# A change to a kernel

A Trainium2 kernel in Tile. Each change is traced through the code before it is run; then its result is given, and at the end why.

## The inputs

From the reference program:

~~~python
D_MODEL = 1024
BATCH = 1
SEQ = 1024
DEPTH = 1
N_MIXERS = 2
FNET_GROUPS = 8
FNET_GROUP_DIM = D_MODEL // FNET_GROUPS
DIFF_HEADS = 8
DK = D_MODEL // (2 * DIFF_HEADS)
DV = 2 * DK
QK_WIDTH = DIFF_HEADS * 2 * DK
V_WIDTH = DIFF_HEADS * DV
Q_BLOCK = 128
ALIBI_MAX_BIAS = 8.0
D_FF = 2816
CONV_WIDTH = 3
LN_EPS = 1e-5
ALPHA = (2.0 * DEPTH) ** 0.25
BETA = (8.0 * DEPTH) ** -0.25
kernel_name = "hybrid_fnet_diffattn_encoder"
_drawn_inputs = setup_inputs
def setup_inputs(seed: int = 0) -> dict:
    key = jax.random.key(seed)
    keys = iter(jax.random.split(key, 64))
    def nrm(shape, scale):
        return jax.random.normal(next(keys), shape, jnp.float32) * scale
    def gain(n):
        return 1.0 + nrm((n,), 0.02)
    d = {}
    d["x"] = nrm((BATCH, SEQ, D_MODEL), 1.0)
    d["c"] = nrm((BATCH, D_MODEL), 1.0)
    def ada(prefix):
        d[prefix + "ada_w"] = nrm((D_MODEL, 6 * D_MODEL), 0.5 * D_MODEL ** -0.5)
        d[prefix + "ada_b"] = nrm((6 * D_MODEL,), 0.01)
    def ln(name):
        d[name + "_g"] = gain(D_MODEL)
        d[name + "_b"] = nrm((D_MODEL,), 0.01)
    def ffn(prefix):
        d[prefix + "ffn_w_up"] = nrm((D_MODEL, 2 * D_FF), BETA * D_MODEL ** -0.5)
        d[prefix + "ffn_conv_w"] = nrm((CONV_WIDTH, 2 * D_FF), CONV_WIDTH ** -0.5)
        d[prefix + "ffn_conv_b"] = nrm((2 * D_FF,), 0.01)
        d[prefix + "ffn_w_down"] = nrm((D_FF, D_MODEL), BETA * D_FF ** -0.5)
    ada("l0_")
    d["l0_fnet_w_out"] = nrm((D_MODEL, D_MODEL), BETA * D_MODEL ** -0.5)
    ln("l0_ln_mix")
    ffn("l0_")
    ln("l0_ln_ffn")
    ada("l1_")
    w_qk = nrm((D_MODEL, 2 * QK_WIDTH), D_MODEL ** -0.5)
    w_v = nrm((D_MODEL, V_WIDTH), BETA * D_MODEL ** -0.5)
    d["l1_attn_w_in"] = jnp.concatenate([w_qk, w_v], axis=1)
    d["l1_attn_lambda_q1"] = nrm((DK,), 0.1)
    d["l1_attn_lambda_k1"] = nrm((DK,), 0.1)
    d["l1_attn_lambda_q2"] = nrm((DK,), 0.1)
    d["l1_attn_lambda_k2"] = nrm((DK,), 0.1)
    d["l1_attn_subln_g"] = gain(DV)
    d["l1_attn_w_out"] = nrm((V_WIDTH, D_MODEL), BETA * V_WIDTH ** -0.5)
    ln("l1_ln_mix")
    ffn("l1_")
    ln("l1_ln_ffn")
    return d
def setup_inputs(seed=0):
    import zlib
    import numpy as np
    out = dict(_drawn_inputs(seed))
    spreads = {}
    factors = {'l0_ada_b': 8.0,
     'l0_ln_mix_g': 7.338,
     'l0_ln_mix_b': 14.852,
     'l0_ffn_conv_b': 64.0,
     'l0_ln_ffn_g': 8.004,
     'l0_ln_ffn_b': 16.336,
     'l0_ffn_w_up': 3.813,
     'l0_ffn_conv_w': 3.782,
     'l0_ffn_w_down': 3.751}
    for name, (base, spread) in spreads.items():
        noise = np.random.default_rng([zlib.crc32(name.encode()), seed]).standard_normal(out[name].shape)
        drawn = base * np.exp(spread * noise) if base else spread * noise
        out[name] = __import__('jax').numpy.asarray(drawn.astype(out[name].dtype))
    for name, factor in factors.items():
        out[name] = (out[name] * factor).astype(out[name].dtype)
    return out
~~~

## The kernel

This version passes the check below. Parts that the changes do not touch are left out, as marked.

~~~python
import math
from contextlib import ExitStack, nullcontext
import concourse.bass as bass
import concourse.tile as tile
from concourse import mybir
from concourse._compat import with_exitstack
F32 = mybir.dt.float32
F32R = mybir.dt.float32r
AF = mybir.ActivationFunctionType
ALU = mybir.AluOpType
MS = bass.MemoryType
S = 1024
D = 1024
F = 2816
NB = F // 128
KT = D // 128
ALPHA = 2.0 ** 0.25
EPS = 1e-5
HALF_DC = 0.5 * S / math.sqrt(S * 128.0)
ON_POOL = frozenset((
    "ve2",
))
IN_NAMES = (
# ... lines 24 to 27 left out
def encoder_layer(ctx: ExitStack, tc: tile.TileContext, I, out: bass.AP):
    nc = tc.nc
    act, dve, pool, pe, sp = nc.scalar, nc.vector, nc.gpsimd, nc.tensor, nc.sync
    cp = ctx.enter_context(tc.tile_pool(name="cp", bufs=1))
    sm = ctx.enter_context(tc.tile_pool(name="sm", bufs=6))
    big = ctx.enter_context(tc.tile_pool(name="big", bufs=1))
    dram = ctx.enter_context(tc.tile_pool(name="dram", bufs=1, space=MS.DRAM))
    def slot(i, shape, dt, name):
        return big.tile([128] + list(shape), dt, tag=f"s{i}", name=name)
    x1d = dram.tile([S, D], F32, name="x1d")
    gd = dram.tile([NB, 128, S], F32, name="gd")
    def split(hi, lo, src, eng=None):
        act.activation(hi, src, AF.Copy)
        (eng or dve).tensor_tensor(lo, src, hi, ALU.subtract)
    def E(name):
        return pool if name in ON_POOL else dve
    mhalf = cp.tile([128, 1], F32, name="mhalf")
    pool.memset(mhalf, -0.5)
    ccol = cp.tile([128, KT], F32, name="ccol")
    sp.dma_start(ccol, I["c"])
    pairs = ((0, 4), (2, 6), (1, 5), (3, 7))
    xt = [None] * 8
    stage_c1 = []
    def c1_load(n):
        while len(stage_c1) < n:
            i = len(stage_c1)
            r = slot(36 + i, [2, 512], F32, f"c1raw{i}")
            sp.dma_start(r, I["dft_seq"][i])
            stage_c1.append(r)
    for pr in pairs:
        for t in pr[::-1]:
            xt[t] = slot(t, [D], F32, f"x{t}")
            sp.dma_start(xt[t], I["x"][128 * t : 128 * t + 128, :])
    c1_load(3)
    sel = cp.tile([128, 4, 128], F32, tag="sel", name="sel")
    pool.memset(sel, 0.0)
    for i in range(4):
        pool.memset(sel[32 * i : 32 * i + 1, i, :], 1.0)
    ca = cp.tile([128, KT], F32, name="ca")
    act.activation(ca, ccol, AF.Silu)
    cb = cp.tile([128, KT, 32], F32, name="cb")
    dve.tensor_copy(cb, ca.unsqueeze(2).broadcast_to([128, KT, 32]))
    ps = ctx.enter_context(tc.tile_pool(name="ps", bufs=1, space=MS.PSUM))
    def bank(i, name, shape=(512,)):
        return ps.tile([128] + list(shape), F32, tag=f"b{i}", name=name)
    n_x = [5]
    def xbank(name):
        n_x[0] += 1
        return bank(n_x[0] % 8, name)
    mod_r = {}
    n_aw = [0]
    AW = {1: (31, 32, 33, 34, 35, 47), 2: (31, 32, 33, 44), 0: (31, 32, 33, 44), 3: (31, 32, 33, 44),
          4: (31, 32, 4, 5, 24, 31, 32, 4), 5: (42, 43)}
    def ada_load(sec, part=0, parts=1, rows=None):
        n = 1024 // parts
        abt = cp.tile([128, 256], F32, tag="abt", bufs=2, name=f"abt{sec}_{part}")
        sp.dma_start(abt[:, : n // 4], I["ada_b"][sec] if parts == 1 else I["ada_b2"][sec, part])
        loaded = abt, [], n // 4, f"{sec}_{part}"
        ada_rows(sec, loaded, rows or range(KT // parts), part, parts)
        return loaded
    def ada_rows(sec, loaded, rows, part=0, parts=1):
        n = 1024 // parts
        c0 = 1024 * sec + n * part
        for i in rows:
            sl = AW[sec]
            w = slot(sl[(i if sec in (4, 5) else n_aw[0]) % len(sl)], [parts, n], F32, f"aw{sec}_{part}_{i}")
            n_aw[0] += 1
            src = I["ada_w"][128 * parts * i : 128 * parts * (i + 1), c0 : c0 + n]
            sp.dma_start(w, src.rearrange("(k p) n -> p k n", p=128))
            loaded[1].extend(w[:, k, :] for k in range(parts))
    pms = {}
    adab = cp.tile([128, 6, 8], F32, name="adab")
    sp.dma_start(adab, I["ada_bc"].rearrange("s p k -> p s k"))
    def ada_mm(sec, loaded, bk=7, kts=range(KT)):
        abt, ws, q, nm = loaded
        if kts[0] == 0:
            pms[sec] = bank(bk, f"ada{nm}", (q,))
        pm = pms[sec]
        for kt in kts:
            for g in range(4):
                pe.matmul(pm[32 * g : 32 * g + 32, :], cb[:, kt, :], ws[kt][:, q * g : q * g + q],
                          start=(kt == 0), stop=(kt == KT - 1), tile_position=(0, 32 * g))
        if kts[-1] == KT - 1:
            if sec in (G1, G2):
                dve.tensor_tensor(abt[:, :q], pm, abt[:, :q], ALU.add)
            else:
                act.activation(abt[:, :q], pm, AF.Copy)
            mod_r[sec] = abt
    def ada_fin(sec, loaded, col, plus=0.0, c0=0):
        abt, ws, q, nm = loaded
        nb_ = q // 128
        pt = bank(7, f"adat{nm}", (nb_, 128))
        for b in range(nb_):
            pe.transpose(pt[:, b, :], abt[:, 128 * b : 128 * b + 128], ident)
        dst, src = col.rearrange("p (i b) -> p i b", b=nb_), pt.rearrange("p b (i r) -> p i b r", r=32)[:, :, :, 0]
        bias = adab[:, sec, c0 : c0 + 4 * nb_].rearrange("p (i b) -> p i b", b=nb_)
        dve.scalar_tensor_tensor(dst, src, plus, bias, ALU.add, ALU.add)
    def ada_col(sec, loaded, *col, **kw):
        ada_mm(sec, loaded)
        ada_fin(sec, loaded, *col, **kw)
    def row_bcast(sec, dst, get_bank, scale=1.0):
        for h in range(2):
            pb = get_bank(f"bc{sec}_{h}")
            for q in range(2):
                pe.matmul(pb[:, 256 * q : 256 * q + 256], sel[:, 2 * h + q, :], mod_r[sec], start=True, stop=True)
            act.activation(dst[:, 512 * h : 512 * h + 512], pb, AF.Copy, scale=scale)
    SH1, SC1, G1, SH2, SC2, G2 = range(6)
    ident = cp.tile([128, 128], F32, name="ident")
    sp.dma_start(ident, I["ident"])
    sc1 = cp.tile([128, 8], F32, name="sc1")
    for part in range(2):
        ada_col(SC1, ada_load(SC1, part, 2), sc1[:, 4 * part : 4 * part + 4], plus=1.0, c0=4 * part)
    sh1 = cp.tile([128, 8], F32, name="sh1")
    dch = slot(45, [512], F32, "dch")
    sp.dma_start(dch, I["dft_ch"])
    altc = cp.tile([128, 1], F32, name="altc")
    sp.dma_start(altc, I["alt"])
    nym = cp.tile([128, 8], F32, name="nym")
    sp.dma_start(nym, I["ny_mask"])
    plain = (0, 2)
    bw = {t: slot(9 + 2 * t, [512], F32, f"bw{t}") for t in plain}
    bh, bl = [], []
    for t in range(4):
        if t in plain:
            hl = slot(8 + 2 * t, [2, 512], F32R, f"bhl{t}")
            pr = ({512: hl[:, 0]}, {512: hl[:, 1]})
        else:
            pr = [slot(8 + 2 * t + i, [D], F32R, f"b{i}{t}") for i in range(2)]
            pr = [{c: v[:, c : c + 512] for c in (0, 512)} for v in pr]
        bh.append(pr[0])
        bl.append(pr[1])
    eh = [[slot(16 + 4 * t + 2 * q, [D], F32R, f"eh{q}{t}") for t in range(2)] for q in range(2)]
    el = [[slot(17 + 4 * t + 2 * q, [D], F32R, f"el{q}{t}") for t in range(2)] for q in range(2)]
    n_f = [2]
    def fold_split(name, a, b, op, h, l, cs):
        if h is None:
            E(f"f{name}_{cs.start}").tensor_tensor(l, a[:, cs], b[:, cs], op)
            return
        v = slot(39 + n_f[0] % 5, [512], F32, f"f{name}_{cs.start}")
        n_f[0] += 1
        E(f"f{name}_{cs.start}").tensor_tensor(v, a[:, cs], b[:, cs], op)
        split(h, l, v, E(f"l{name}_{cs.start}"))
    def c1_split(i):
        h = slot(25 + 2 * i, [2, 512], F32R, f"c1h{i}")
        l = slot(26 + 2 * i, [2, 512], F32R, f"c1l{i}")
        split(h, l, stage_c1[i], E(f"c1l{i}"))
        c1h.append(h)
        c1l.append(l)
    c1h, c1l = [], []
    early_dve = ExitStack()
    early_dve.enter_context(tc.manual_schedule(engines={mybir.EngineType.DVE}))
    rs_, nmu_ = {}, {}
    def stats(t, t4):
        ve = sm.tile([128, 2], F32, tag="ve2", bufs=4, name=f"vea{t}")
        mu = sm.tile([128, 2], F32, tag="mu2", bufs=4, name=f"mua{t}")
        if t in (0, 2):
            junk = slot(46, [D], F32, f"junk{t}")
            su = sm.tile([128, 2], F32, tag="su2", name=f"sua{t}")
            act.activation(junk, xt[t4], AF.Copy, accum_out=su[:, 0:1])
            dve.tensor_scalar(mu[:, 1:2], su[:, 0:1], -1.0 / D, None, ALU.mult)
            act.activation(junk, xt[t4], AF.Square, bias=mu[:, 1:2], accum_out=su[:, 1:2])
        todo = ((0, t),) if t in (0, 2) else ((1, t4), (0, t))
        for i, tt in todo:
            st = sm.tile([128, 2, 6], F32, tag="st", name=f"sta{tt}")
            for q in range(2):
                dve.bn_stats(st[:, q, :], xt[tt][:, 512 * q : 512 * q + 512])
            mv = sm.tile([128, 2], F32, tag="mv", name=f"mva{tt}")
            dve.bn_aggr(mv, st)
            dve.tensor_scalar(ve[:, i : i + 1], mv[:, 1:2], EPS, None, ALU.add)
            dve.tensor_scalar(mu[:, i : i + 1], mv[:, 0:1], -1.0, None, ALU.mult)
        if t in (0, 2):
            dve.tensor_scalar(ve[:, 1:2], su[:, 1:2], 1.0 / D, EPS, ALU.mult, ALU.add)
        rs = sm.tile([128, 2], F32, tag="rs2", bufs=4, name=f"rsa{t}")
        pool.tensor_tensor(rs, ve, mhalf.broadcast_to([128, 2]), ALU.pow)
        rs_[t], nmu_[t] = rs, mu
    def scaled(t, t4):
        rs = rs_[t]
        nb = sm.tile([128, 2], F32, tag="nb2", bufs=4, name=f"nba{t}")
        dve.tensor_tensor(nb, nmu_[t], rs, ALU.mult)
        act.activation(xt[t4], xt[t4], AF.Identity, scale=rs[:, 1:2], bias=nb[:, 1:2])
        act.activation(xt[t], xt[t], AF.Identity, scale=rs[:, 0:1], bias=nb[:, 0:1])
    def fold_b(t, c0):
        fold_split(f"b{t}", xt[t], xt[t + 4], ALU.subtract, bh[t].get(c0), bl[t].get(c0, bw.get(t)), slice(c0, c0 + 512))
    def fold_s(t, c0):
        cs = slice(c0, c0 + 512)
        E(f"s{t}_{c0}").tensor_tensor(xt[t][:, cs], xt[t][:, cs], xt[t + 4][:, cs], ALU.add)
    def fold_e(p, c0):
        cs = slice(c0, c0 + 512)
        for q, op in ((0, ALU.add), (1, ALU.subtract)):
            fold_split(f"e{q}{p}", xt[p], xt[p + 2], op, eh[q][p][:, cs], el[q][p][:, cs], cs)
    stats(0, 4)
    stats(2, 6)
    scaled(0, 4)
    stats(1, 5)
    scaled(2, 6)
    fold_b(0, 0)
    stats(3, 7)
    fold_b(2, 0)
    scaled(1, 5)
    fold_s(0, 0)
    fold_s(2, 0)
    scaled(3, 7)
    def first_part(v, a, b, op, h):
        v = slot(v, [512], F32, f"ff{v}")
        dve.tensor_tensor(v, a[:, 0:512], b[:, 0:512], op)
        act.activation(h, v, AF.Copy)
        return v
    def low_part(v, h, l):
        dve.tensor_tensor(l, v, h, ALU.subtract)
    def e_first(q, p, v):
        return first_part(v, xt[p], xt[p + 2], (ALU.add, ALU.subtract)[q], eh[q][p][:, 0:512])
    c1_split(0)
    v1 = first_part(39, xt[1], xt[5], ALU.subtract, bh[1][0])
    e00 = e_first(0, 0, 40)
    c1_split(1)
    e10 = e_first(1, 0, 41)
    low_part(v1, bh[1][0], bl[1][0])
    c1_split(2)
    low_part(e00, eh[0][0][:, 0:512], el[0][0][:, 0:512])
    v3 = first_part(42, xt[3], xt[7], ALU.subtract, bh[3][0])
    fold_s(1, 0)
    fold_s(3, 0)
    e01 = e_first(0, 1, 43)
    low_part(v3, bh[3][0], bl[3][0])
    low_part(e10, eh[1][0][:, 0:512], el[1][0][:, 0:512])
    e11 = e_first(1, 1, 39)
    low_part(e01, eh[0][1][:, 0:512], el[0][1][:, 0:512])
    low_part(e11, eh[1][1][:, 0:512], el[1][1][:, 0:512])
    early_dve.close()
    dch_hl = slot(24, [2, 512], F32R, "dch_hl")
    dch_h, dch_l = dch_hl[:, 0], dch_hl[:, 1]
    nyt = slot(48, [8, 128], F32R, "nyt")
    for t, t4 in pairs:
        fold_b(t, 512)
    for t, t4 in pairs:
        fold_s(t, 512)
    for p in (0, 1):
        fold_e(p, 512)
    split(dch_h, dch_l, dch, E("dchl"))
    pool.memset(nyt.bitcast(F32), 0.0)
    for r in (0, 32, 64):
        act.activation(nyt.rearrange("p a b -> p (a b)")[:, r : r + 904 : 129], altc.broadcast_to([128, 8]), AF.Copy)
    w_raw = {}
    w_slots = ((39, 43), (45, 46), (47, 35), (34, 6))
    def w_prep(gp):
        a = slot(w_slots[gp][0], [D], F32, f"wa{gp}")
        b = slot((38, 42)[gp % 2], [D], F32, f"wb{gp}")
        e = slot(w_slots[gp][1], [D], F32, f"we{gp}")
        sp.dma_start(a, I["w_ab"][0, :, gp, :])
        sp.dma_start(b, I["w_ab"][1, :, gp, :])
        pool.tensor_tensor(e, a, b, ALU.add)
        pool.tensor_tensor(a, a, b, ALU.subtract)
        w_raw[gp] = (e, a)
    g1 = slot(7, [D], F32, "g1")
    ada_mm(G1, ada_load(G1))
    for gp in range(4):
        w_prep(gp)
    P_t, Q_t = [None] * 4, [None] * 4
    zn = cp.tile([128, 128], F32R, name="zn")
    pool.memset(zn.bitcast(F32), 0.0)
    dcs = cp.tile([128, 8, 2], F32, name="dcs")
    u5 = cp.tile([128, 2, 8, 2], F32R, name="u5")
    pN = bank(6, "pN")
    n_o = [0]
    def hl3(ps_ap, hi_l, lo_l, hi_r, lo_r, first, last):
        pe.matmul(ps_ap, hi_l, hi_r, start=first, stop=False)
        pe.matmul(ps_ap, hi_l, lo_r, start=False, stop=False)
        pe.matmul(ps_ap, lo_l, hi_r, start=False, stop=last)
    def obank(name):
        n = n_o[0]
        n_o[0] += 1
        return bank((0, 1, 4, 2, 5, 3)[n] if n < 6 else (n - 6) % 4, name)
    def mm_odd(c):
        c0 = c // 4 * 512
        cs = slice(128 * c - c0, 128 * c - c0 + 128)
        po = obank(f"po{c}")
        for i, t in enumerate((0, 2, 1, 3)):
            if c0 not in bh[t]:
                pe.matmul(po, bw[t][:, cs], stage_c1[t // 2][:, t % 2, :], start=(i == 0), stop=(i == 3))
                continue
            hl3(po, bh[t][c0][:, cs], bl[t][c0][:, cs], c1h[t // 2][:, t % 2, :], c1l[t // 2][:, t % 2, :], i == 0, i == 3)
        return po
    def mm_even(c):
        cs = slice(128 * c, 128 * c + 128)
        pv = obank(f"pe{c}")
        for q in range(2):
            fs = slice(256 * q, 256 * q + 256)
            for t in range(2):
                hl3(pv[:, fs], eh[q][t][:, cs], el[q][t][:, cs], c1h[2][:, t, fs], c1l[2][:, t, fs], t == 0, t == 1)
        return pv
    def odd(u):
        return u.rearrange("p (h i r) -> p h i r", h=2, r=2)[:, :, :, 1]
    def even(u):
        return u.rearrange("p (h i r) -> p r h i", h=2, r=4)[:, 0:4:2]
    uv = {}
    LOOK = 2
    pos_ = {c: mm_odd(c) for c in range(LOOK)}
    for c in range(8):
        pv = mm_even(c)
        po = pos_.pop(c)
        uh = slot(2 * (c % 3), [1024], F32R, f"uh{c}")
        ul = slot(2 * (c % 3) + 1, [1024], F32R, f"ul{c}")
        po_v = po.rearrange("p (h i) -> p h i", h=2)
        pv_v = pv.rearrange("p (q h i) -> p q h i", q=2, h=2)
        sc = sc1[:, c : c + 1]
        act.activation(odd(uh), po_v, AF.Identity, scale=sc)
        dve.scalar_tensor_tensor(odd(ul), po_v, sc, odd(uh), ALU.mult, ALU.subtract)
        last_u = act.activation(even(uh), pv_v, AF.Identity, scale=sc)
        dve.scalar_tensor_tensor(even(ul), pv_v, sc, even(uh), ALU.mult, ALU.subtract)
        dve.tensor_scalar(dcs[:, c, :], pv[:, 0:256:128], sc, None, ALU.mult)
        uv[c] = (uh, ul)
        if c + LOOK < 8:
            pos_[c + LOOK] = mm_odd(c + LOOK)
        for k, u in enumerate((uh, ul)):
            pe.matmul(pN, nyt[:, c, :], u[:, 0:512], start=(c == 0 and k == 0), stop=(c == 7 and k == 1))
        if c % 2 == 0:
            continue
        gp = c // 2
        pp = bank(4, f"pp{gp}")
        pq = bank(5, f"pq{gp}")
        for dst, base, rng in ((pp, 0, slice(0, 512)), (pq, 256, slice(512, 1024))):
            for e in range(2):
                uh, ul = uv[2 * gp + e]
                ls = slice(base + 128 * e, base + 128 * e + 128)
                hl3(dst, dch_h[:, ls], dch_l[:, ls], uh[:, rng], ul[:, rng], e == 0, e == 1)
        P_t[gp] = slot(36 + gp, [2, 512], F32R, f"P{gp}")
        Q_t[gp] = slot(40 + gp, [2, 512], F32R, f"Q{gp}")
        split(P_t[gp][:, 0, :], P_t[gp][:, 1, :], pp)
        pool.memset(Q_t[gp][:, :, 0:1].bitcast(F32), 0.0)
        split(Q_t[gp][:, 0, 1:512], Q_t[gp][:, 1, 1:512], pq[:, 1:512])
        if c == 1:
            row_bcast(G1, g1, lambda n: bank(4 + int(n[-1]), n), 1.0 / ALPHA)
            for gp in range(4):
                for w in w_raw[gp]:
                    dve.tensor_tensor(w, w, g1, ALU.mult)
        if c == 1:
            ada_col(SH1, ada_load(SH1), sh1)
            shpm = cp.tile([128, 8, 2], F32, name="shpm")
            for k, sgn in ((0, 1.0), (1, -1.0)):
                dve.tensor_scalar(shpm[:, :, k], sh1, sgn * HALF_DC, None, ALU.mult)
        if c == 3:
            sh2 = cp.tile([128, 8], F32, name="sh2")
            ada_col(SH2, ada_load(SH2), sh2)
    alt = cp.tile([128, 128], F32R, name="alt")
    act.activation(alt, altc.broadcast_to([128, 128]), AF.Copy)
    W = {}
    for gp in range(4):
        for k, w in enumerate(w_raw[gp]):
            h = slot(8 + 4 * gp + 2 * k, [D], F32R, f"wh{gp}_{k}")
            l = slot(9 + 4 * gp + 2 * k, [D], F32R, f"wl{gp}_{k}")
            with tc.issue_after(last_u.ins) if gp >= 2 else nullcontext():
                split(h, l, w)
            W[gp, k] = (h, l)
    zt = slot(34, [2, 4, 128], F32R, "zt")
    pool.memset(zt.bitcast(F32), 0.0)
    wr = slot(6, [D], F32, "wnr")
    pool.memset(wr, 0.0)
    for r in (0, 32, 64):
        wr_ins = sp.dma_start(wr[r : r + 8, :], I["w_ny"])
    sc2 = cp.tile([128, 8], F32, name="sc2")
    with tc.issue_after(wr_ins.ins):
        l_sc2 = ada_load(SC2, rows=range(0, 5))
    dve.tensor_tensor(wr, wr, g1, ALU.mult)
    wn = slot(45, [D], F32R, "wn")
    act.activation(wn, wr, AF.Copy)
    dve.tensor_tensor(wn[32:40], wr[32:40], wn[32:40], ALU.subtract)
    dve.tensor_tensor(dcs, dcs, shpm, ALU.add)
    split(u5[:, 0], u5[:, 1], dcs)
    p5 = bank(4, "p5", (4, 2))
    for e in range(2):
        ls = slice(128 * e, 128 * e + 128)
        hl3(p5, dch_h[:, ls], dch_l[:, ls], u5[:, 0, e::2, :], u5[:, 1, e::2, :], e == 0, e == 1)
    split(zt[:, 0, :, 0], zt[:, 1, :, 0], p5[:, :, 1])
    for gp in range(4):
        split(P_t[gp][:, 0, 0:1], P_t[gp][:, 1, 0:1], p5[:, gp, 0:1])
    p8 = bank(5, "p8", (8, 2))
    for k in range(2):
        pe.matmul(p8, alt, u5[:, k], start=(k == 0), stop=(k == 1))
    nyk = slot(44, [512], F32R, "nyk")
    act.activation(nyk[:, 1:512], pN[:, 1:512], AF.Copy)
    dve.tensor_tensor(nyk[64:72, 1:512], pN[64:72, 1:512], nyk[64:72, 1:512], ALU.subtract)
    for k, dst in ((0, nyk[:, 0:1]), (1, zn[:, 0:1])):
        n5 = cp.tile([128, 1], F32, name=f"n5_{k}")
        n5j = cp.tile([128, 8], F32, name=f"n5j_{k}")
        dve.scalar_tensor_tensor(n5j, p8[:, :, k], 1.0, nym, ALU.mult, ALU.mult, accum_out=n5)
        act.activation(dst, n5, AF.Copy)
        dve.tensor_tensor(dst[64:72], n5[64:72], dst[64:72], ALU.subtract)
    mixg = slot(47, [D], F32, "mixg")
    sp.dma_start(mixg, I["mix_g"])
    mixb = slot(46, [D], F32, "mixb")
    sp.dma_start(mixb, I["mix_b"])
    h2t = []
    def inv_std(ss, name, eps=EPS):
        ve = sm.tile([128, 1], F32, tag="ve", name=f"ve_{name}")
        dve.tensor_scalar(ve, ss, 1.0 / D, eps, ALU.mult, ALU.add)
        rs = sm.tile([128, 1], F32, tag="rs", name=f"rs_{name}")
        pool.tensor_tensor(rs, ve, mhalf, ALU.pow)
        return rs
    TILES = (1, 2, 0, 3)
    mix, hs_ = {}, {}
    def mix_mm(n_t, h, between=None):
        t = TILES[n_t]
        ts_ = slice(128 * t, 128 * t + 128)
        if h == 0:
            xr = []
            for m, src in ((0, I["x"]), (1, I["xm"])):
                v = slot(25 + (2 * n_t + m) % 3, [D], F32, f"xr{t}_{m}")
                sp.dma_start(v, src[ts_, :])
                xr.append(v)
            s_ = [slot((30, 33, 28, 29)[(2 * n_t + m) % 4], [D], F32, f"s{t}_{m}") for m in range(2)]
            mix[n_t] = xr, s_, [sm.tile([128, 2], F32, tag=f"sum{m}", name=f"sum{t}_{m}") for m in range(2)], {}
        hs = slice(512 * h, 512 * h + 512)
        pa = bank((4 * n_t + 2 * h) % 6, f"A{t}_{h}")
        pb = bank((4 * n_t + 2 * h + 1) % 6, f"B{t}_{h}")
        mix[n_t][3][h] = pa, pb
        def a_mm(gp):
            hl3(pa, P_t[gp][:, 0, ts_], P_t[gp][:, 1, ts_], W[gp, 0][0][:, hs], W[gp, 0][1][:, hs], gp == 0, False)
        def b_mm(gp):
            hl3(pb, Q_t[gp][:, 0, ts_], Q_t[gp][:, 1, ts_], W[gp, 1][0][:, hs], W[gp, 1][1][:, hs],
                gp == 0, gp == 3 and t > 0)
        if (n_t, h) == (3, 1):
            for gp in range(4):
                a_mm(gp)
                b_mm(gp)
            pe.matmul(pa, nyk[:, ts_], wn[:, hs], start=False, stop=True)
            return
        for gp in range(4):
            a_mm(gp)
        if between:
            between()
        for gp in range(4):
            b_mm(gp)
        pe.matmul(pa, nyk[:, ts_], wn[:, hs], start=False, stop=True)
        if t == 0:
            for gp in range(4):
                hl3(pb, zt[:, 0, gp, :], zt[:, 1, gp, :], W[gp, 0][0][:, hs], W[gp, 0][1][:, hs], False, False)
            pe.matmul(pb, zn, wn[:, hs], start=False, stop=True)
    def mix_ev(n_t, h):
        xr, s_, sums, banks = mix[n_t]
        pa, pb = banks[h]
        hs = slice(512 * h, 512 * h + 512)
        for m in range(2):
            dve.tensor_tensor(xr[m][:, hs], xr[m][:, hs], pa, ALU.add)
        for m in range(2):
            dve.scalar_tensor_tensor(s_[m][:, hs], pb, (-1.0, 1.0)[m], xr[m][:, hs], ALU.mult, ALU.add,
                                     accum_out=sums[m][:, h : h + 1])
    def mix_norm(n_t):
        t = TILES[n_t]
        xr, s_, sums, _ = mix[n_t]
        for m in range(2):
            nm = f"m{t}_{m}"
            x1 = s_[m]
            nmu = sm.tile([128, 1], F32, tag="nmu", name=f"nmu{nm}")
            dve.tensor_scalar(nmu, sums[m][:, 0:1], sums[m][:, 1:2], -1.0 / D, ALU.add, ALU.mult)
            ss = sm.tile([128, 1], F32, tag="ss", name=f"ss{nm}")
            act.activation(xr[m], x1, AF.Square, bias=nmu, accum_out=ss)
            rs = inv_std(ss, nm, EPS / ALPHA**2)
            sx = sm.tile([128, 1], F32, tag="sx", name=f"sx{nm}")
            dve.scalar_tensor_tensor(x1, x1, nmu, mixg, ALU.add, ALU.mult)
            dve.scalar_tensor_tensor(x1, x1, rs, mixb, ALU.mult, ALU.add, accum_out=sx)
            sp.dma_start(x1d[512 * m + 128 * t : 512 * m + 128 * t + 128, :], x1)
            nmu2 = sm.tile([128, 1], F32, tag="nmu2", name=f"nmv{nm}")
            dve.tensor_scalar(nmu2, sx, -1.0 / D, None, ALU.mult)
            hh = slot((35, (48, 48, 34, 34)[n_t])[m], [D], F32, f"h{nm}")
            ss2 = sm.tile([128, 1], F32, tag="ss2", name=f"st{nm}")
            act.activation(hh, x1, AF.Square, bias=nmu2, accum_out=ss2)
            rs2 = inv_std(ss2, "h" + nm)
            nb = sm.tile([128, 1], F32, tag="nb", name=f"nb{nm}")
            pool.tensor_tensor(nb, nmu2, rs2, ALU.mult)
            if n_t < 3 or m:
                pool.tensor_scalar(hh, x1, rs2, nb, ALU.mult, ALU.add)
            else:
                act.activation(hh, x1, AF.Identity, scale=rs2, bias=nb)
            hs_[n_t, m] = hh
    def mix_tr(n_t, m, qs=(0, 1)):
        t = TILES[n_t]
        ts_ = slice(128 * t, 128 * t + 128)
        hh, nm = hs_[n_t, m], f"m{t}_{m}"
        for q in qs:
            pt = bank(6 + q, f"tr{nm}_{q}", (4, 128))
            for b in range(4):
                k = 4 * q + b
                pe.transpose(pt[:, b, :], hh[:, 128 * k : 128 * k + 128], ident)
            for b in range(4):
                k = 4 * q + b
                if m == 0:
                    parts = [(h2t[k][:, ts_], pt[:, b, :])]
                elif t == 0:
                    parts = [(h2t[k][:, 512:513], pt[:, b, 0:1]), (h2t[k][:, 897:1024][:, ::-1], pt[:, b, 1:128])]
                else:
                    parts = [(h2t[k][:, 897 - 128 * t : 1025 - 128 * t][:, ::-1], pt[:, b, :])]
                for dst, src in parts:
                    if n_t < 2 or (n_t == 2 and m == 0) or b % 2:
                        act.activation(dst, src, AF.Identity, scale=sc2[:, k : k + 1], bias=sh2[:, k : k + 1])
                    else:
                        dve.tensor_scalar(dst, src, sc2[:, k : k + 1], sh2[:, k : k + 1], ALU.mult, ALU.add)
    raws = {}
    def up_load(j):
        sl = {0: (24, 27), 1: (40, 41), 3: (0, 30)}.get(j, (27, 30) if j % 2 else (28, 29))
        raws[j] = []
        for q in range(2):
            r = slot(sl[q], [4, 256], F32, f"wu{j}_{q}")
            sp.dma_start(r, I["w_up"][j, q])
            raws[j].append(r)
    def plain_w(j, slots, vs=(0, 1)):
        res = {}
        for kh in range(2):
            for v in vs:
                o = slot(slots[2 * kh + v], [2, 4, 128], F32R, f"a{j}_{kh}{v}")
                src = raws[j][kh][:, :, 128 * v : 128 * v + 128]
                act.activation(o[:, 0], src, AF.Copy)
                E(f"a{j}").tensor_tensor(o[:, 1], src, o[:, 0], ALU.subtract)
                for q in range(4):
                    res[4 * kh + q, v] = (o[:, 0, q, :], o[:, 1, q, :])
        return res
    def ends(a):
        return a.rearrange("p (a b) -> p a b", b=128)[:, 0::7]
    GRP = (lambda a: a[:, 128:384], lambda a: a[:, 641:897], ends, lambda a: a[:, 384:642])
    front = ExitStack()
    front.enter_context(tc.manual_schedule(engines={mybir.EngineType.PE}))
    l_g2 = []
    def g2_part(k0, k1):
        if k0 < 0:
            l_g2.append(ada_load(G2, rows=range(0, k1)))
            return
        ada_mm(G2, l_g2[0], bk=2, kts=range(k0, k1))
        if k1 < KT:
            ada_rows(G2, l_g2[0], range(k1, 2 * k1 - k0))
    def sc2_part(k0, k1):
        ada_mm(SC2, l_sc2, kts=range(k0, k1))
        if k1 < KT:
            ada_rows(SC2, l_sc2, range(k1, KT))
# ... lines 560 to 583 left out
    B = {(kh, ph): [h2t[4 * kh + q][:, 512 * ph : 512 * ph + 512] for q in range(4)] for kh in range(2) for ph in range(2)}
# ... lines 585 to 587 left out
    def h_split(gi):
        parts = (slice(0, 128), slice(897, 1024)) if gi == 2 else ((128, 384), (641, 897), None, (384, 642))[gi]
        for g in parts if gi == 2 else (slice(*parts),):
            for k in range(KT):
                split(Hh[k][:, g], Hl[k][:, g], h2t[k][:, g], dve)
# ... lines 593 to 598 left out
    def quarter(kh, ph):
        r = slice(512 * ph, 512 * ph + 512)
        return [Hh[4 * kh + q][:, r] for q in range(4)], [Hl[4 * kh + q][:, r] for q in range(4)]
    for kh in range(2):
        ops[f"B{kh + 1}1"], ops[f"B{kh + 1}2"] = quarter(kh, 0), quarter(kh, 1)
    def t_op(name, n, pieces):
        hi, lo = [], []
        for i in range(2):
            h = slot(T_slots[16 + 4 * n + 2 * i], [2, 512], F32R, f"T{name}h{i}")
            l = slot(T_slots[17 + 4 * n + 2 * i], [2, 512], F32R, f"T{name}l{i}")
            for q in range(2):
                split(h[:, q, :], l[:, q, :], pieces[2 * i + q])
                hi.append(h[:, q, :])
                lo.append(l[:, q, :])
        ops[name] = (hi, lo)
    def comb(name, x, y, op, sl):
        out_ = []
        for i in range(2):
            v = slot(sl + i, [2, 512], F32, f"{name}_{i}") if sl is not None else None
            for q in range(2):
                o = x[2 * i + q] if v is None else v[:, q, :]
                E(name).tensor_tensor(o, x[2 * i + q], y[2 * i + q], op)
                out_.append(o)
        return out_
    cw = cp.tile([128, NB, 2, 4], F32, name="cw")
    sp.dma_start(cw, I["cw"])
    def plain_mm(acc, w, v, g):
        for k in range(KT):
            hl3(acc, *w[k, v], g(Hh[k]), g(Hl[k]), k == 0, k == KT - 1)
    def gated(j, u_v, u_g):
        gate_out(j, u_g, gate_conv(j, u_v, u_g))
    def gate_conv(j, u_v, u_g, tts=None, vs=(0, 1)):
        tv = []
        for v in vs:
            u = (u_v, u_g)[v]
            tt = slot(tts[v] if tts else 3 + (2 * j + v) % 3, [S], F32, f"t{j}_{v}")
            w = cw[:, j, v, :]
            act.activation(tt, u, AF.Identity, scale=w[:, 1:2], bias=w[:, 3:4])
            dve.scalar_tensor_tensor(tt[:, 1:S], u[:, 0 : S - 1], w[:, 0:1], tt[:, 1:S], ALU.mult, ALU.add)
            dve.scalar_tensor_tensor(tt[:, 0 : S - 1], u[:, 1:S], w[:, 2:3], tt[:, 0 : S - 1], ALU.mult, ALU.add)
            tv.append(tt)
        return tv
    def gate_out(j, u_g, tv):
        act.activation(tv[1], tv[1], AF.Gelu)
        gg = u_g
        dve.scalar_tensor_tensor(gg[:, 0:512], tv[0][:, 0:512], -1.0, tv[1][:, 0:512], ALU.mult, ALU.mult)
        dve.tensor_tensor(gg[:, 512:513], tv[0][:, 512:513], tv[1][:, 512:513], ALU.mult)
        dve.tensor_tensor(gg[:, 513:1024][:, ::-1], tv[0][:, 513:1024], tv[1][:, 513:1024], ALU.mult)
        pool.dma_start(gd[j], gg)
# ... lines 648 to 650 left out
    def first_mm(j, gi):
        g = GRP[gi]
        for v in range(2):
            dst = g(uf[j][v])
            acc = bank((4, 5, 0, 1, 3)[n_f1[0] % 5], f"x{j}_{gi}{v}", tuple(dst.shape[1:]))
            n_f1[0] += 1
            plain_mm(acc, first_w[j], v, g)
            act.activation(dst, acc, AF.Copy)
# ... lines 659 to 679 left out
    def t3_split(qs):
        for q in qs:
            split(ops["T3"][0][q], ops["T3"][1][q], B[0, 1][q])
    def minus(x):
        for v in x:
            act.activation(v, v, AF.Copy, scale=-1.0)
    def add_to(x, y):
        for q in range(4):
            pool.dma_start(x[q], y[q], accum_op=ALU.add)
# ... lines 689 to 699 left out
    for j in range(2, NB):
# ... lines 701 to 707 left out
        def sums12():
            dve.tensor_tensor(S1, A21, A22, ALU.add)
            dve.tensor_tensor(S2, S1, A11, ALU.subtract)
        def sums34():
            dve.tensor_tensor(S3, A11, A21, ALU.subtract)
            dve.tensor_tensor(S4, A12, S2, ALU.subtract)
# ... lines 714 to 718 left out
        def a_split(upto):
            while len(o_of) < min(upto, 7):
                n = len(o_of)
                o = slot(A_first.get(j, A_slots)[n], [2, 4, 128], F32R, f"a{j}_{n}")
                split(o[:, 0], o[:, 1], a_of[n])
                o_of.append(o)
# ... lines 725 to 776 left out
        if j == 2:
            front.close()
        gated(j, uv_, ug_)
    NK = NB // 2
    PAIRS = [(k, min(2, NK - k)) for k in range(0, NK, 2)]
    NP = len(PAIRS)
# ... lines 783 to 787 left out
    def w_load(kh, nh, i, slots=None):
        k, n = PAIRS[i]
        w = slot((slots or bq[kh, nh])[i], [n, 512], F32, f"wd{kh}{nh}_{k}{'r' if slots else ''}")
        r0 = 128 * (NK * kh + k)
        sp.dma_start(w, I["w_down"][r0 : r0 + 128 * n, 512 * nh : 512 * nh + 512].rearrange("(k p) n -> p k n", p=128))
        Bq[kh, nh, i] = w
    def g_load(mh, kh, i, dst=None):
        k, n = PAIRS[i]
        n_g[0] += dst is None
        g = dst if dst is not None else slot((33, 34, 47, 48)[n_g[0] % 4 - 1], [n, 512], F32, f"gr{n_g[0]}")
        k0 = NK * kh + k
        sp.dma_start(g, gd[k0 : k0 + n, :, 512 * mh : 512 * mh + 512].rearrange("k p c -> p k c"))
        return g
    def sub(eng, d, x, y):
        eng.tensor_tensor(d, x, y, ALU.subtract)
        return d
    def block(i, of, name):
        return slot(bq[of][i], [PAIRS[i][1], 512], F32, f"{name}{i}")
    W_OF = {1: (0, 0), 2: (1, 0), 5: (0, 1), 6: (1, 1)}
    def load_w(p, i):
        if p in W_OF:
            w_load(*W_OF[p], i)
    def load_g(p, i):
        if p == 1:
            raw_g[p, i] = g_load(0, 0, i)
        elif p == 2:
            raw_g[p, i] = g_load(0, 1, i, block(i, (1, 1), "gA12_"))
        elif p == 5:
            Sg[i] = g_load(1, 0, i, block(i, (1, 0), "Sg"))
            raw_g[p, i] = g_load(1, 1, i)
        elif p == 7:
            raw_g[p, i] = g_load(0, 0, i)
        elif p == 4:
            raw_g[p, i] = g_load(1, 1, i, block(i, (1, 0), "gA22_"))
    ADDED = {6: (0, 0), 3: (0, 1), 7: (1, 0)}
    def add_block(p, i):
        if p not in ADDED:
            return
        mh, kh = ADDED[p]
        k, n = PAIRS[i]
        k0 = NK * kh + k
        pool.dma_start(raw_g[p, i] if p == 7 else Sg[i],
                       gd[k0 : k0 + n, :, 512 * mh : 512 * mh + 512].rearrange("k p c -> p k c"), accum_op=ALU.add)
    def comb_w(p, i):
        B = {(kh, nh): Bq.get((kh, nh, i)) for kh in range(2) for nh in range(2)}
# ... lines 833 to 843 left out
    def add_w(p, i):
        if p == 7:
            pool.dma_start(Bq[0, 0, i], Bq[0, 1, i], accum_op=ALU.add)
        elif p == 4:
            k, n = PAIRS[i]
            r0 = 128 * (NK + k)
            pool.dma_start(Bq[0, 1, i], I["w_down"][r0 : r0 + 128 * n, 0:512].rearrange("(k p) n -> p k n", p=128),
                           accum_op=ALU.add)
    def comb_g(p, i):
        r = raw_g.pop((p, i), None)
        if p == 5:
            dve.tensor_tensor(Sg[i], Sg[i], r, ALU.add)
        return Sg[i] if p in (5, 6, 3) else r
    fin = bq[0, 0] + bq[1, 1]
    n_op = [0]
    def operands(p, i, ab):
# ... lines 860 to 863 left out
        for side in range(2):
# ... lines 865 to 869 left out
            if single:
                hl = slot((25, 26)[side], [2, 512], F32R, f"d{p}_{side}s{i}")
                h, l = hl[:, 0:1], hl[:, 1:2]
            else:
                h = slot(h_s, [PAIRS[i][1], 512], F32R, f"d{p}_{side}h{i}")
# ... lines 875 to 878 left out
    L, R = slice(0, 512), slice(512, 1024)
    C = [[slot(c, [D], F32, f"C{hf}_{m}") for m, c in enumerate(sl)] for hf, sl in enumerate(((0, 1, 4, 5), (2, 6, 7, 3)))]
    xr = {}
    def xu_load(q, h):
        v = slot((35, 44)[q], [2, 512], F32, f"xu{q}_{h}")
        sp.dma_start(v, x1d[256 * q : 256 * q + 256, 512 * h : 512 * h + 512].rearrange("(m p) n -> p m n", p=128))
        for m in range(2):
            xr[0, 2 * q + m, h] = v[:, m, :]
    def x_load(half, m):
        xr[half, m] = slot((35, 44, 47, 48)[m], [D], F32, f"xf{half}_{m}")
        r0 = 512 * half + 128 * m
        sp.dma_start(xr[half, m], x1d[r0 : r0 + 128, :])
    def store(half, m):
        r0 = 512 * half + 128 * m
        (pool, sp)[half].dma_start(out[r0 : r0 + 128, :], C[half][m])
    def evac(p, m, x):
# ... lines 895 to 910 left out
        else:
# ... lines 912 to 914 left out
            rs = sm.tile([128, 1], F32, tag="rs", name=f"rs{nm}")
            if m in sq_rows:
                dve.tensor_tensor(t, x[0], g2[:, L], ALU.mult)
                dve.scalar_tensor_tensor(c1[:, L], t, 1.0, c1[:, L], ALU.mult, ALU.add, accum_out=st[:, 0:1])
                nmu = sm.tile([128, 1], F32, tag="nmu", name=f"nmu{nm}")
                dve.tensor_scalar(nmu, st[:, 0:1], st[:, 1:2], -1.0 / D, ALU.add, ALU.mult)
                ss = sm.tile([128, 1], F32, tag="ss", name=f"ss{nm}")
                junk = cp.tile([128, D], mybir.dt.bfloat16, tag="sel", name=f"junk{nm}")
                act.activation(junk, c1, AF.Square, bias=nmu, accum_out=ss)
                ve = sm.tile([128, 1], F32, tag="ve", name=f"ve{nm}")
                dve.tensor_scalar(ve, ss, 1.0 / D, EPS, ALU.mult, ALU.add)
                pool.tensor_tensor(rs, ve, mhalf, ALU.pow)
            else:
# ... lines 928 to 931 left out
                mv = sm.tile([128, 2], F32, tag="mv", name=f"mv{nm}")
                dve.bn_aggr(mv, st)
                ve = sm.tile([128, 1], F32, tag="ve", name=f"ve{nm}")
                dve.tensor_scalar(ve, mv[:, 1:2], EPS, None, ALU.add)
                pool.tensor_tensor(rs, ve, mhalf, ALU.pow)
                nmu = sm.tile([128, 1], F32, tag="nmu", name=f"nmu{nm}")
# ... lines 938 to 940 left out
            if nd < D:
                nb = sm.tile([128, 1], F32, tag="nb", name=f"nb{nm}")
# ... lines 943 to 951 left out
    def x_parts(m):
        return 2 if m in (3,) else 1
    sums = [cp.tile([128, 2], F32, name=f"sumu{m}") for m in range(4)]
    def upper_half(m, h):
        c0, hs = C[0][m][:, 512 * h : 512 * h + 512], slice(512 * h, 512 * h + 512)
        E(f"uh{h}").tensor_tensor(c0, c0, g2[:, hs], ALU.mult)
        dve.scalar_tensor_tensor(c0, xr[0, m, h], ALPHA, c0, ALU.mult, ALU.add, accum_out=sums[m][:, h : h + 1])
    def upper(m):
        nmu = sm.tile([128, 1], F32, tag="nmu", name=f"nmufu{m}")
        dve.tensor_scalar(nmu, sums[m][:, 0:1], sums[m][:, 1:2], -1.0 / D, ALU.add, ALU.mult)
        normed(0, m, nmu)
    def normed(half, m, nmu):
        c, nm = C[half][m], f"fn{half}{m}"
        ss = sm.tile([128, 1], F32, tag="ss", name=f"ss{nm}")
        junk = cp.tile([128, D], mybir.dt.bfloat16, tag="sel", name=f"junk{nm}")
        act.activation(junk, c, AF.Square, bias=nmu, accum_out=ss)
        rs = inv_std(ss, nm)
        nb = sm.tile([128, 1], F32, tag="nb", name=f"nb{nm}")
        E(f"unb{m}").tensor_tensor(nb, nmu, rs, ALU.mult)
        act.activation(c, c, AF.Identity, scale=rs, bias=nb)
        E(f"ug{m}").tensor_tensor(c, c, ffg, ALU.mult)
        E(f"ub{m}").tensor_tensor(c, c, ffb, ALU.add)
        store(half, m)
    st1 = []
    def lower(m):
# ... lines 977 to 981 left out
        if m in sq_rows:
            st = sm.tile([128, 2], F32, tag=f"stl{m}", bufs=1, name=f"stl{m}")
# ... lines 984 to 987 left out
        st = sm.tile([128, D // n, 6], F32, tag=f"stl{m}", bufs=1, name=f"stl{m}")
# ... lines 989 to 994 left out
    TAIL = {3: 2, 7: 2, 4: 4}
    acc, late = None, []
    XL = {(7, 5): (1, 0), (4, 0): (1, 1), (4, 1): (1, 2), (4, 2): (1, 3)}
    UL = {(2, 5): (0, 0), (5, 0): (1, 0), (3, 1): (0, 1), (3, 2): (1, 1)}
# ... lines 999 to 1067 left out
    def cs(k, f):
        return f(2.0 * np.pi * ((n * k[None, :]) % S) / S) * scale
# ... lines 1070 to 1077 left out
    s0 = cs(k0, np.sin)
# ... lines 1079 to 1102 left out
def _order():
    return list(range(513)) + list(range(1023, 512, -1))
def arrange(i):
    import numpy as np
    def rows(v):
        return np.ascontiguousarray(np.broadcast_to(v, (128, v.shape[0])))
# ... lines 1109 to 1136 left out
def kernel(**inputs):
# ... lines 1138 to 1143 left out
    aps = {
        k: nc.dram_tensor(f"in_{k}_dram", a.shape, mybir.dt.from_np(a.dtype), kind="ExternalInput").ap()
        for k, a in arrays.items()
    }
    out = nc.dram_tensor("out_0_dram", (S, D), F32, kind="ExternalOutput").ap()
# ... lines 1149 to 1153 left out
~~~

## The check

Each version is built for the chip and then run in the instruction-level simulator with its race detector on. The run must end, and the outputs must be finite and agree with the reference within bounds. A version can fail by a data race, a semaphore race, a deadlock, NaN or inf, wrong values, a read of memory that it has not written, or a refusal by the build. The simulator fills memory that was never written with NaN and refuses most reads of bytes that still belong to an earlier tile. Tile gives a tile its slot at its first write; tiles of one tag take their slots in the order in which the code first writes them, while other ready work may be reordered; a deadlock over slots is found when the kernel is built.

## Change 1, to the kernel above

~~~diff
--- before.py
+++ after.py
@@ -253,16 +253,9 @@
     e11 = e_first(1, 1, 39)
     low_part(e01, eh[0][1][:, 0:512], el[0][1][:, 0:512])
     low_part(e11, eh[1][1][:, 0:512], el[1][1][:, 0:512])
-    early_dve.close()
     dch_hl = slot(24, [2, 512], F32R, "dch_hl")
     dch_h, dch_l = dch_hl[:, 0], dch_hl[:, 1]
     nyt = slot(48, [8, 128], F32R, "nyt")
-    for t, t4 in pairs:
-        fold_b(t, 512)
-    for t, t4 in pairs:
-        fold_s(t, 512)
-    for p in (0, 1):
-        fold_e(p, 512)
     split(dch_h, dch_l, dch, E("dchl"))
     pool.memset(nyt.bitcast(F32), 0.0)
     for r in (0, 32, 64):
@@ -336,6 +329,17 @@
         dve.scalar_tensor_tensor(even(ul), pv_v, sc, even(uh), ALU.mult, ALU.subtract)
         dve.tensor_scalar(dcs[:, c, :], pv[:, 0:256:128], sc, None, ALU.mult)
         uv[c] = (uh, ul)
+        if c == 0:
+            fold_b(0, 512)
+            fold_b(2, 512)
+        if c == 1:
+            early_dve.close()
+            fold_b(1, 512)
+            fold_b(3, 512)
+            for t, t4 in pairs:
+                fold_s(t, 512)
+            for p in (0, 1):
+                fold_e(p, 512)
         if c + LOOK < 8:
             pos_[c + LOOK] = mm_odd(c + LOOK)
         for k, u in enumerate((uh, ul)):
~~~

### Trace

1. Hunks, in order.
- Hunk 1 removes `early_dve.close()` after the last `low_part`, and the three loops that call `fold_b(t, 512)`, `fold_s(t, 512)` and `fold_e(p, 512)`. Touched: tiles `x0`..`x7` (tags s0..s7), the staging tiles at `39 + n_f[0] % 5` (s39..s43), `bhl0`, `bhl2` and `b01`..`b13` (s8..s15), `eh`/`el` (s16..s23), `bw0` and `bw2` (s9, s13).
- Hunk 2 puts the same calls into the loop over `c`, after `uv[c] = (uh, ul)`. At c == 0: `fold_b(0, 512)` and `fold_b(2, 512)`. At c == 1: `early_dve.close()`, then `fold_b(1, 512)`, `fold_b(3, 512)`, four `fold_s`, two `fold_e`. No explicit semaphores, banks or shapes change. The manual DVE schedule now spans everything from its opening up to its close at c == 1.

2. Are the columns 512..1023 of the split operands written before their first read in code? `mm_odd(c)` has `c0 = c // 4 * 512`, so c = 0..3 read only the low half. `pos_` starts with c = 0 and 1; `mm_odd(2)` is written at c == 0, `mm_odd(3)` at c == 1 and `mm_odd(4)` at c == 2. `mm_even(c)` reads `eh[q][t][:, 128c : 128c+128]`, so the upper half first matters at c == 4. All the moved writes come at c <= 1, so the data dependency alone is met. This is evidently the purpose of the move.

3. Do the staging slots keep their numbers? `n_f = [2]`. The earlier calls `fold_b(0, 0)` and `fold_b(2, 0)` have `bh[t].get(0)` equal to None for t in `plain`, and return before `n_f` advances. So the moved calls use: fb0_512 s41, fb2_512 s42, fb1_512 s43, fb3_512 s39, then the two `fold_e` calls s40, s41, s42, s43. The numbers are the same as before, but the code position relative to other users of those tags has changed.

4. Who else uses s0..s7 between the old position and the new one? The loop at c == 0 has
`uh = slot(2 * (c % 3), [1024], F32R, f"uh{c}")` and
`ul = slot(2 * (c % 3) + 1, [1024], F32R, f"ul{c}")`,
so `uh0` is in s0 and `ul0` in s1. The previous tiles of those tags are `x0` and `x1` (`xt[t] = slot(t, [D], F32, f"x{t}")`). The first write of `uh0` is `act.activation(odd(uh), po_v, AF.Identity, scale=sc)`, and that of `ul0` is `dve.scalar_tensor_tensor(odd(ul), ...)`. Each of these tags has `bufs=1`, so the new tile waits until every accessor of the old one has finished.

5. When does `x0` finish now? It is read by `fold_b(0, 512)` at c == 0, read and rewritten by `fold_s(0, 512)` at c == 1, and read by `fold_e(0, 512)` at c == 1, through `a[:, cs]` with `a = xt[0]`. `x1` is read by `fold_b(1, 512)`, `fold_s(1, 512)` and `fold_e(1, 512)`, all at c == 1. `E(...)` returns `dve` for these names, because `ON_POOL` holds only "ve2". So the releases of s0 and s1 hang on DVE instructions written after the c == 0 DVE instructions.

6. Could DVE run those folds ahead of the write of `ul0`? Ordinary ready work may be reordered, but `early_dve.enter_context(tc.manual_schedule(engines={mybir.EngineType.DVE}))` is still open: its close is now inside `if c == 1`. Under it the DVE instructions stay as written. The order at c == 0 is: odd `ul0`, even `ul0`, `dcs`, then the two `fold_b`; at c == 1: odd `ul1`, even `ul1`, `dcs`, then the close, then the remaining folds. The folds at c == 1 follow the close, so whether one of them could pass the earlier manual block rests on the scheduler. If they cannot, odd `ul0` waits for s1, s1 waits for `x1`, and `x1` waits for `fold_b(1, 512)`, later on the same queue. That is a cycle. Since the printed lines do not show how a closed manual block is ordered against later DVE work, a second route is worth testing.

7. Is there a cycle wholly inside the manual block, or one that does not need it? Consider `w_prep`, written before the loop. `w_slots = ((39, 43), (45, 46), (47, 35), (34, 6))`, with `b` in `(38, 42)[gp % 2]`. For gp == 3: `wa3` s34, `wb3` s42, `we3` s6. `pool.tensor_tensor(e, a, b, ALU.add)` is the first write of `we3` and needs s6, whose holder is `x6`. `x6` is now still to be read by `fold_b(2, 512)`. That call's first write is its staging tile in s42, which must follow `wb3` in the tag's code order and wait for its release. `wb3` is released only after that pool add and the subtract behind it. So: the pool add waits for `x6`; `x6` waits for `fold_b(2, 512)`; `fold_b(2, 512)` waits for `wb3`; `wb3` waits for the pool add. The cycle closes with no reliance on DVE ordering.

8. Does an early release break it? `fold_b(2, 512)` goes through `v = slot(39 + n_f[0] % 5, ...)`, since `bh[2].get(512)` is `hl[:, 0]`, not None; s42 is therefore really used. `n_f` is 3 at that call: 39 + 3 = 42. The cycle stands.

9. The same check for s43 and fb1_512: the earlier tile is `we0`, still to be read by `split(h, l, w)` after the loop, with `h` in s8. s8 is held by `bhl0` until `mm_odd(7)`. `mm_odd(4)` already needs `bh[1][512]`, which is split out of fb1_512. `we0` waits on s8, s8 on the matmuls, the matmuls on fb1_512, and fb1_512 on `we0`: a third closed ring. In the version before, the staging tiles were written ahead of `w_prep` in code, so none of these rings existed.

10. Remaining places. `g1` in s7 is first written by `row_bcast` at c == 1, after the folds that read `x7` in code, so it adds no ring. `P_t[0]` s36 and `Q_t[0]` s40 also follow the folds. The new operands are SBUF float32 or float32r elementwise, identical to those of the old calls, and no space is added. The Trainium skill does not say how tags are ordered; the check's own statement does.

11. Weighing: steps 7 to 9 give two cycles over slots that hold on every schedule consistent with first writes in code order, and step 6 gives a third route if the manual order holds against later work. All are met when slots are assigned, before any value could be wrong or any stale byte read. The forecast is that the build finds a deadlock over slots.

Verdict before the run: it deadlocks (chance of passing: 2 in 100).

### Result

The version deadlocked.

~~~text
DeadlockException: Deadlock detected!
Tile xr1_0_1070 (needed by I-1071, InstDMACopy from kernel.py::439) is waiting for a slot of tag 's25' of pool 'big' (bufs=1); all of that tag's slots are held by c1h0_321.
Tile xr2_0_1188 (needed by I-1189, InstDMACopy from kernel.py::439) is waiting for a slot of tag 's27' of pool 'big' (bufs=1); all of that tag's slots are held by c1h1_331.
Tile xr1_1_1072 (needed by I-1073, InstDMACopy from kernel.py::439) is waiting for a slot of tag 's26' of pool 'big' (bufs=1); all of that tag's slots are held by c1l0_322.
Tile zt_1004 (needed by I-1005, InstMemset from kernel.py::386) is waiting for a slot of tag 's34' of pool 'big' (bufs=1); all of that tag's slots are held by wa3_441.
Tile mixg_1064 (needed by I-1065, InstDMACopy from kernel.py::420) is waiting for a slot of tag 's47' of pool 'big' (bufs=1); all of that tag's slots are held by wa2_434.
Tile uh0_484 (needed by I-486, InstActivation from kernel.py::326) is waiting for a slot of tag 's0' of pool 'big' (bufs=1); all of that tag's slots are held by x0_74.
Tile uh1_523 (needed by I-525, InstActivation from kernel.py::326) is waiting for a slot of tag 's2' of pool 'big' (bufs=1); all of that tag's slots are held by x2_78.
Tile uh2_679 (needed by I-681, InstActivation from kernel.py::326) is waiting for a slot of tag 's4' of pool 'big' (bufs=1); all of that tag's slots are held by x4_72.
Tile fb3_512_535 (needed by I-536, InstTensorTensor from kernel.py::168) is waiting for a slot of tag 's39' of pool 'big' (bufs=1); all of that tag's slots are held by wa0_420.
Tile pe2_666 (needed by I-667, InstMatmult from kernel.py::286) is waiting for a slot of tag 'b0' of pool 'ps' (bufs=1); all of that tag's slots are held by po0_453.
Tile pe3_701 (needed by I-702, InstMatmult from kernel.py::286) is waiting for a slot of tag 'b2' of pool 'ps' (bufs=1); all of that tag's slots are held by po2_499.
[cut]
~~~

## Trying a fix

Steps 4 to 6 found uh0 waiting on s0, held by x0; step 9's ring over W fits fb3_512 on s39, held by wa0. The message is cut. Repair: free slots for u pairs 0 and 1, and w_prep behind the folds, whose release vacates 34, 35, 46, 47.

~~~diff
--- before.py
+++ after.py
@@ -274,6 +274,4 @@
     g1 = slot(7, [D], F32, "g1")
     ada_mm(G1, ada_load(G1))
-    for gp in range(4):
-        w_prep(gp)
     P_t, Q_t = [None] * 4, [None] * 4
     zn = cp.tile([128, 128], F32R, name="zn")
@@ -319,6 +317,6 @@
         pv = mm_even(c)
         po = pos_.pop(c)
-        uh = slot(2 * (c % 3), [1024], F32R, f"uh{c}")
-        ul = slot(2 * (c % 3) + 1, [1024], F32R, f"ul{c}")
+        uh = slot((34, 46)[c] if c < 2 else 2 * (c % 3), [1024], F32R, f"uh{c}")
+        ul = slot((35, 47)[c] if c < 2 else 2 * (c % 3) + 1, [1024], F32R, f"ul{c}")
         po_v = po.rearrange("p (h i) -> p h i", h=2)
         pv_v = pv.rearrange("p (q h i) -> p q h i", q=2, h=2)
@@ -341,4 +339,6 @@
             for p in (0, 1):
                 fold_e(p, 512)
+            for gp in range(4):
+                w_prep(gp)
         if c + LOOK < 8:
             pos_[c + LOOK] = mm_odd(c + LOOK)
~~~

Pairs 0 and 1 of `uh` and `ul` no longer need x0 to x3, and the staging tiles precede every w_prep tile of tags 39, 42 and 43. The w_prep tiles in 34, 35, 46 and 47 wait only for matmuls of c <= 1, which need no W. Each tile is 4 KiB, as those tags already hold, so space is unchanged. The main risk is an unseen ring around the manual DVE order. Chance of passing: 86 in 100.

The patched version passed the check.

The run confirms that all three edits together give a version that builds and agrees with the reference; it was not run on a chip. The patch cures the fault and keeps every hunk of the change; it gives up `w_prep` running ahead of the `c` loop. No edit was tested alone. "whose release vacates 34, 35, 46, 47" is false of the folds: moving `w_prep` vacates them. "wait only for matmuls" is false too: DVE subtracts also read `uh`.

## Why change 1 failed

The deciding rule is the check's own: tiles of one tag are first written in code order, and each new tile of a `bufs=1` tag waits for the last use of the old one. No moved call may therefore be needed to free a slot that it itself waits for. Before the change the folds stood ahead of `w_prep` and of the `c` loop, so every earlier holder could finish first.

On a chip. The build stops while the instructions are being ordered, so no program exists and nothing reaches a chip.

The trace in hindsight. The forecast was right. Step 7's ring holds by the printed code and needs no DVE order; step 9's ring through `we0` also holds. The printed part of the message shows `uh0` waiting for the slot of `x0` and `fb3_512` for that of `wa0`; it is cut, and has no line for `we3` or `fb2_512`.

Step 10 is false: "so it adds no ring". `g1` waits for `x7`, `x7` for `fold_b(3, 512)`, that call for `wa0` in s39, and `wa0` for its multiplication by `g1`.

Step 1 lists "`bw0` and `bw2` (s9, s13)" as touched. For c0 = 512 `bl[t]` has its own entry, so neither is written.

Step 6 left its doubt on how a closed block is ordered, by way of `x1`. `x0` and `fold_b(0, 512)`, inside the open block, close that ring. The patched version has none of these rings.

To carry over. When calls are moved past code that reuses their `bufs=1` tags, list for each moved call the staging slot and the source tiles, and follow each tile of those tags that the call was moved past, to see whether its first or its last use waits, even through another tile, for the moved call. Inside a manual schedule that is still open, count the written order of that engine's instructions as a wait too.
